# Two-layer modulated token mixer with gated convolutional feed-forward network

A Trainium2 kernel in Tile, and a series of changes to it. Each change is traced through the code, then its result is given.

The kernel runs two layers over six 128-token tiles, four latent and two context, and writes the latent rows. Tokens are normalised, transposed into feature-major `xT`, modulated with `modT`, and split into high and low F32R halves; `mm3` then forms each product from three matmuls. Each layer runs the mixers, an output projection with a post-norm, and a feed-forward part with a convolution between its two projections. TensorE accumulates in eight one-bank PSUM pools handed out by `bank` in rings or by number, while VectorE and ScalarE evacuate and normalise, GpSimd shares in the splits, and SyncE issues the loads. Tile derives the waits between accesses to its tiles from the order in which the code writes and reads them, and the modulation units are closures called directly or popped from `queue` by `fill`.

## The inputs

The reference program's inputs, by name, type and shape:

~~~text
x: float32 [1, 512, 1024]
c: float32 [1, 1024]
ctx: float32 [1, 256, 1024]
c_ctx: float32 [1024]
w_mod: float32 [2, 1024, 6144]
b_mod: float32 [2, 6144]
w_in: float32 [2, 1024, 2080]
gla_w_gate: float32 [2, 2, 16, 128]
gla_b_gate: float32 [2, 2, 128]
gla_norm_w: float32 [2, 256]
pool_w: float32 [2, 4, 64, 64]
pool_scale: float32 [2, 256]
sgu_w: float32 [2, 4, 128, 128]
sgu_b: float32 [2, 4, 128]
sgu_ln_w: float32 [2, 256]
sgu_ln_b: float32 [2, 256]
cm_conv_w: float32 [2, 31, 256]
cm_conv_b: float32 [2, 256]
cm_ln_w: float32 [2, 256]
cm_ln_b: float32 [2, 256]
w_out: float32 [2, 1024, 1024]
ffn_w_up: float32 [2, 1024, 5632]
ffn_conv_w: float32 [2, 3, 3, 5632]
ffn_w_down: float32 [2, 2816, 1024]
post_ln_w: float32 [2, 2, 1024]
post_ln_b: float32 [2, 2, 1024]
~~~

## The kernel

This version passes the check below. Parts that the changes do not touch are left out, as marked.

~~~python
from contextlib import ExitStack
import numpy as np
import concourse.bass as bass
import concourse.tile as tile
from concourse import mybir
from concourse._compat import with_exitstack
F32 = mybir.dt.float32
F32R = mybir.dt.float32r
I32 = mybir.dt.int32
AF = mybir.ActivationFunctionType
ALU = mybir.AluOpType
AX = mybir.AxisListType
PSUM = bass.MemoryType.PSUM
DRAM = bass.MemoryType.DRAM
D = 1024
KT = 8
LAT = 512
CTX = 256
TOK = LAT + CTX
NT = TOK // 128
DEPTH = 2
HID = 2816
NF = HID // 128
ALPHA = (2 * DEPTH) ** 0.25
EPS = 1e-6
QSCALE = 32 ** -0.5
ZPAD = 8
ZW = ZPAD + LAT + 2 * ZPAD + CTX + ZPAD
CPAD = 15
CW = CPAD + LAT + 2 * CPAD + CTX + CPAD
COUT = CW - 2 * CPAD
CCTX = LAT + 2 * CPAD
CONSTS = [("tri_f", 128), ("tri_b", 128), ("str_f", 128), ("str_b", 128),
          ("msk_f", 64), ("msk_b", 64), ("ones", 64), ("hm", 4), ("sel8", 8), ("iedge", 32), ("iw", 2), ("bmT", 64), ("sel", 4), ("bgT", 16), ("ident", 128)]
MIXW = [("sgu_b", 256), ("sgu_lnw", 2), ("sgu_lnb", 2), ("gla_n", 2), ("sgu_wT", 512),
# ... lines 36 to 42 left out
CO, NCONST = offsets(CONSTS)
MO, NMIX = offsets(MIXW)
KORD = (0, 1, 6, 7, 2, 3, 4, 5)
PAIRS = ((0, 1), (3, 4), (2, 5))
@with_exitstack
def kernel_body(
    ctx: ExitStack,
    tc: tile.TileContext,
    xin: bass.AP,
    cT: bass.AP,
    crow: bass.AP,
    wmod0: bass.AP,
    wmodR: bass.AP,
    wmodT: bass.AP,
    bmod: bass.AP,
    w_feat: bass.AP,
    w_tokA: bass.AP,
    w_tokB: bass.AP,
    w_out: bass.AP,
    w_up: bass.AP,
    w_down: bass.AP,
    mixw: bass.AP,
    convw: bass.AP,
    post_w: bass.AP,
    post_b: bass.AP,
    consts: bass.AP,
    out: bass.AP,
):
    nc = tc.nc
    V, S, G, PE = nc.vector, nc.scalar, nc.gpsimd, nc.tensor
    base = ctx.enter_context(tc.tile_pool(name="base", bufs=1))
    hpool = ctx.enter_context(tc.tile_pool(name="hpool", bufs=1))
    wst = ctx.enter_context(tc.tile_pool(name="wst", bufs=3))
    whi = ctx.enter_context(tc.tile_pool(name="whi", bufs=4))
    wlo = ctx.enter_context(tc.tile_pool(name="wlo", bufs=4))
    tiny = ctx.enter_context(tc.tile_pool(name="tiny", bufs=4))
    dram = ctx.enter_context(tc.tile_pool(name="dram", bufs=1, space=DRAM))
    pbank = [ctx.enter_context(tc.tile_pool(name=f"pb{i}", bufs=1, space=PSUM)) for i in range(8)]
    ring = {}
    def rings(**kw):
        for n, r in kw.items():
            ring[n] = [r, 0]
    def bank(name, pool="big"):
        if isinstance(pool, int):
            i = pool
        else:
            r, c = ring[pool]
            i = r[c % len(r)]
            ring[pool][1] += 1
        return pbank[i].tile([128, 512], F32, tag=f"pb{i}", name=name)
    cst = base.tile([128, NCONST], F32, name="cst")
    C = {n: cst[:, a:b] for n, (a, b) in CO.items()}
    ident = C["ident"]
    mskf = base.tile([128, 64], I32, name="mskf")
    mskb = base.tile([128, 64], I32, name="mskb")
    nhalf = base.tile([128, 8], F32, name="nhalf")
    V.memset(nhalf, -0.5)
    cvw = base.tile([128, DEPTH, 2 * NF, 9], F32, name="cvw")
    hl = [hpool.tile([128, LAT], F32R, name=f"hl{k}") for k in range(KT)]
    ll = [hpool.tile([128, LAT], F32R, name=f"ll{k}") for k in range(KT)]
    hc = [hpool.tile([128, CTX], F32R, name=f"hc{k}") for k in range(KT)]
    lc = [hpool.tile([128, CTX], F32R, name=f"lc{k}") for k in range(KT)]
# ... lines 105 to 110 left out
    def f(ap):
        return ap.bitcast(F32)
    def sub_lo(eng, lo, src, hi):
        eng.tensor_tensor(out=lo, in0=src, in1=f(hi), op=ALU.subtract)
    def load_st(src, n):
        st = wst.tile([128, 1024], F32, tag="st", name="st")
        dst = st[:, :n]
        if len(src.shape) == 3:
            dst = dst.rearrange("p (a c) -> p a c", a=src.shape[1])
        nc.sync.dma_start(out=dst, in_=src)
        return st
    def load_w(src, n, lo_eng=None, st=None):
        st = st or load_st(src, n)
        hi = whi.tile([128, 1024], F32R, tag="hi", name="hi")
        lo = wlo.tile([128, 1024], F32R, tag="lo", name="lo")
        S.activation(out=hi[:, :n], in_=st[:, :n], func=AF.Copy)
        if lo_eng is V:
            sub_lo(V, lo[:, :n], st[:, :n], hi[:, :n])
        else:
            for a, b in ((0, n // 2), (n // 2, n)):
                sub_lo(G, lo[:, a:b], st[:, a:b], hi[:, a:b])
        return hi, lo
    def mm3(ps, wh, wl, xh, xl, first, last, w_stationary=True):
        if w_stationary:
            PE.matmul(ps, wh, xh, start=first, stop=False)
            PE.matmul(ps, wh, xl, start=False, stop=False)
            PE.matmul(ps, wl, xh, start=False, stop=last)
        else:
            PE.matmul(ps, xh, wh, start=first, stop=False)
            PE.matmul(ps, xh, wl, start=False, stop=False)
            PE.matmul(ps, xl, wh, start=False, stop=last)
    def rstd(var, n, name, mul=1.0, pool=tiny):
        r = pool.tile([128, n], F32, tag=name, name=name, bufs=3)
# ... lines 144 to 146 left out
    def normalize(dst, src, name, pool=tiny):
        n = len(src)
        mv = pool.tile([128, n, 2], F32, tag=f"bmv_{name}0", name=f"bmv_{name}", bufs=2)
        for i, x in enumerate(src):
            w = x.shape[-1]
            nb = (w + 511) // 512
            st = pool.tile([128, 2, 6], F32, tag=f"bst_{name}", name=f"bst_{name}", bufs=2)
            for j in range(nb):
                V.bn_stats(out=st[:, j, :], in_=x[:, j * 512:min(w, (j + 1) * 512)])
            V.bn_aggr(out=mv[:, i], in_=st[:, :nb, :])
        r = rstd(mv[:, :n, 1], n, f"rs_{name}", pool=pool)
        for i, x in enumerate(src):
            V.tensor_scalar(out=dst[i], in0=x, scalar1=mv[:, i, 0:1], scalar2=r[:, i:i + 1],
                            op0=ALU.subtract, op1=ALU.mult)
    def stats(x, name):
        st = tiny.tile([128, 2, 6], F32, tag=f"bst_{name}", name=f"bst_{name}", bufs=2)
        for j in range(2):
            V.bn_stats(out=st[:, j, :], in_=x[:, j * 512:(j + 1) * 512])
        return moments(st, name)
    def moments(st, name):
        mv = tiny.tile([128, 2], F32, tag=f"bmv_{name}", name=f"bmv_{name}", bufs=2)
        V.bn_aggr(out=mv, in_=st)
        r = rstd(mv[:, 1:2], 1, f"rs_{name}")
        nm = tiny.tile([128, 1], F32, tag=f"nm_{name}", name=f"nm_{name}", bufs=2)
        V.scalar_tensor_tensor(out=nm, in0=mv[:, 0:1], scalar=-1.0, in1=r, op0=ALU.mult, op1=ALU.mult)
        return mv[:, 0:1], r[:, 0:1], nm[:, 0:1]
    scT = base.tile([128, KT, 32], F32, name="scT")
    scr = base.tile([128, KT, 2], F32, name="scr")
    V.memset(scT, 0.0)
    nc.sync.dma_start(out=scr, in_=cT)
    S.activation(out=scT[:, :, 0:2], in_=scr, func=AF.Silu)
    modT = {}
    behind = [None]
    gates_d = {}
    def mod_units(l, pi, ms, ring, pool):
        m = base.tile([128, 2, KT, 2], F32, name=f"modT{l}{pi}")
        modT[l, pi] = m
        def close(k, ps):
            row = ms.tile([128, 128], F32, tag="row", name="row", bufs=2)
            S.activation(out=row, in_=ps[:, :128], func=AF.Copy)
            PE.matmul(ps[:, 128:132], row, C["sel"], start=True, stop=True)
            bo = ((l * 2 + pi) * 2) * KT
            bt = C["bmT"][:, bo:bo + 2 * KT].rearrange("p (i k) -> p i k", i=2)[:, :, k:k + 1]
            V.tensor_tensor(out=m[:, :, k, :], in0=ps[:, 128:132].rearrange("p (i v) -> p i v", i=2),
                            in1=bt.to_broadcast([128, 2, 2]), op=ALU.add)
            V.tensor_scalar(out=m[:, 1, k, :], in0=m[:, 1, k, :], scalar1=1.0, scalar2=None, op0=ALU.add)
        def step(k):
            ps = bank("md", pool)
            st = ring.tile([128, 2, KT, 128], F32, tag="ms", name="ms")
            dma = nc.sync.dma_start(out=st, in_=wmod0[k].rearrange("p (i a c) -> p i a c", i=2, a=KT))
            behind[0] = dma.ins if hasattr(dma, "ins") else dma
            for a in range(KT):
                for ci in range(2):
                    r = 32 * (2 * ci + a % 2)
                    PE.matmul(ps[r:r + 32, :128], scT[:, a, :], st[:, ci, a, :], start=(a < 2), stop=(a >= KT - 2))
            close(k, ps)
        return [lambda k=k: step(k) for k in range(KT)]
    def row_units(l, pi, ms):
        hold = {}
        def step(c0, k):
            if c0 == 0 and k == 0:
                hold["ps"] = bank("mg", "md")
            ps = hold["ps"]
            st = ms.tile([128, 4, 256], F32, tag="ms", name="ms")
            nc.sync.dma_start(out=st, in_=wmodR[2 if l else pi - 1, c0 // 256, k].rearrange("p (j c) -> p j c", j=4))
            for j in range(4):
                PE.matmul(ps[32 * j:32 * j + 32, c0:c0 + 256], scT[:, k, :], st[:, j, :],
                          start=(k == 0), stop=(k == KT - 1))
            if c0 == 0 or k < KT - 1:
                return
            mr = ms.tile([128, 512], F32, tag="mr", name="mr", bufs=1)
            if pi == 2:
                nc.sync.dma_start(out=mr, in_=bmod[l])
                V.tensor_tensor(out=mr, in0=ps, in1=mr, op=ALU.add)
                g = dram.tile([4, 2, 512], F32, name=f"gates{l}")
                for j in range(4):
                    nc.sync.dma_start(out=g[j], in_=mr[32 * j:32 * j + 2, :])
                gates_d[l] = g
                return
            m = modT[l, pi]
            S.activation(out=mr, in_=ps, func=AF.Copy)
            for c in range(4):
                PE.matmul(ps[:, c * 8:c * 8 + 8], mr[:, c * 128:(c + 1) * 128], C["sel8"], start=True, stop=True)
            bo = ((l * 2 + pi) * 2) * KT
            bt = C["bmT"][:, bo:bo + 2 * KT].rearrange("p (i k) -> p i k", i=2)
            for c in range(4):
                V.tensor_tensor(out=m[:, :, c::4, :],
                                in0=ps[:, c * 8:c * 8 + 8].rearrange("p (i h v) -> p i h v", i=2, h=2),
                                in1=bt[:, :, c::4].unsqueeze(3).to_broadcast([128, 2, 2, 2]), op=ALU.add)
            V.tensor_scalar(out=m[:, 1], in0=m[:, 1], scalar1=1.0, scalar2=None, op0=ALU.add)
        if pi < 2:
            modT[l, pi] = base.tile([128, 2, KT, 2], F32, name=f"modT{l}{pi}")
        return [lambda c0=c0, k=k: step(c0, k) for c0 in (0, 256) for k in range(KT)]
    def dot_units(l, ms):
        sc = ms.tile([128, D], F32, name="scB", bufs=1)
        nc.sync.dma_start(out=sc, in_=crow[0].partition_broadcast(128))
        S.activation(out=sc, in_=sc, func=AF.Silu)
        ga = ms.tile([128, 2, KT], F32, name="ga", bufs=1)
        m = base.tile([128, 2, KT, 2], F32, name=f"modT{l}1")
        modT[l, 1] = m
        def dot(ch, k, dst):
            st = ms.tile([128, D], F32, tag="ms", name="ms")
            nc.sync.dma_start(out=st, in_=wmodT[ch, k])
            V.scalar_tensor_tensor(out=st, in0=st, scalar=1.0, in1=sc, op0=ALU.mult, op1=ALU.mult, accum_out=dst)
        def gate(i, k):
            dot(i, k, ga[:, i, k:k + 1])
            if (i, k) != (1, KT - 1):
                return
            V.tensor_tensor(out=ga, in0=ga, in1=C["bgT"].rearrange("p (i k) -> p i k", i=2), op=ALU.add)
            pt = bank("gaT", "md")
            PE.transpose(pt[:16, :128], ga.rearrange("p i k -> p (i k)"), ident)
            gr = ms.tile([16, 128], F32, name="gr", bufs=1)
            S.activation(out=gr, in_=pt[:16, :128], func=AF.Copy)
            g = dram.tile([16, 128], F32, name=f"gates{l}")
            nc.sync.dma_start(out=g, in_=gr)
            gates_d[l] = g.rearrange("(i h c) p -> (i h) (c p)", i=2, h=2).unsqueeze(1)
        def feat(i, k):
            dot(2 + i, k, m[:, i, k, 0:1])
            if (i, k) != (1, KT - 1):
                return
            bo = ((l * 2 + 1) * 2) * KT
            bt = C["bmT"][:, bo:bo + 2 * KT].rearrange("p (i k) -> p i k", i=2)
            V.tensor_tensor(out=m[:, :, :, 0], in0=m[:, :, :, 0], in1=bt, op=ALU.add)
            V.tensor_scalar(out=m[:, 1, :, 0], in0=m[:, 1, :, 0], scalar1=1.0, scalar2=None, op0=ALU.add)
        return [lambda f=f, i=i, k=k: f(i, k) for f in (gate, feat) for i in range(2) for k in range(KT)]
    queue = []
    def fill(n):
        with tc.issue_after(behind[0]):
            for _ in range(min(n, len(queue))):
                queue.pop(0)()
    def to_hT(xh, t0, m, work, bufs=2):
        v = 0 if t0 < 4 else 1
        n = len(xh)
        for kk in range(0, KT, 2):
# ... lines 281 to 285 left out
            for k in (kk, kk + 1):
                src = pt[:, (k - kk) * 256:(k - kk) * 256 + n * 128]
                ht = work.tile([128, 256], F32, tag="ht", name="ht", bufs=bufs)
# ... lines 289 to 297 left out
    def src_x(l, t):
        if l == 0:
            return xin[t * 128:(t + 1) * 128, :]
        return xd[t]
    def post_ln(l, i, grp, ps, work, gates, w, b, xsrc, done):
        z = {}
        for t in grp:
            z[t] = work.tile([128, D], F32, tag="z", name="z", bufs=3 if i else 4)
# ... lines 306 to 313 left out
    def norms(l, i, grp, z, work, w, b, done):
        pend = []
        for t in grp:
# ... lines 317 to 325 left out
            d = dram.tile([128, D], F32, name=f"x{l}_{i}_{t}")
            nc.sync.dma_start(out=d, in_=z[t])
            xd[t] = d
            xh = work.tile([128, D], F32, tag="xh", name="xh", bufs=2 if i else 3)
# ... lines 330 to 338 left out
    def ln_consts(l, i, work):
        w = work.tile([128, D], F32, tag="w", name="lnw", bufs=1)
        b = work.tile([128, D], F32, tag="b", name="lnb", bufs=1)
        nc.sync.dma_start(out=w, in_=post_w[l, i].partition_broadcast(128))
        nc.sync.dma_start(out=b, in_=post_b[l, i].partition_broadcast(128))
        return w, b
    def gate_get(l, i, work):
        have = {}
        def get(t):
            v = 0 if t < 4 else 1
            if have.get("v") != v:
                g = work.tile([128, D], F32, tag="g", name="g", bufs=1)
                for h in range(2):
                    nc.sync.dma_start(out=g[:, h * 512:(h + 1) * 512],
                                      in_=gates_d[l][2 * i + h, v].partition_broadcast(128))
                have.update(v=v, g=g)
            return have["g"]
        return get
# ... lines 357 to 362 left out
    def mixers(l, ms=None, pre=()):
# ... lines 364 to 367 left out
        order_t = [*range(nt)]
        es = ExitStack()
        keep = es.enter_context(tc.tile_pool(name=f"keep{l}", bufs=1))
        mx = es.enter_context(tc.tile_pool(name=f"mx{l}", bufs=1))
        def slot(name, w=TOK, pool=None):
            return (pool or mx).tile([128, w], F32, name=name)
        mw = keep.tile([128, NMIX], F32, name="mw")
        nc.sync.dma_start(out=mw, in_=mixw[l])
        M = {n: mw[:, a:b] for n, (a, b) in MO.items()}
        cmw5 = keep.tile([128, 62], F32, name="cmw5")
        V.tensor_scalar(out=cmw5, in0=M["cmw"], scalar1=0.5, scalar2=None, op0=ALU.mult)
        half = keep.tile([128, 3, 2], F32, name="half")
        for i, n in enumerate(("gla_n", "cmlnw", "cmlnb")):
            V.tensor_scalar(out=half[:, i], in0=M[n], scalar1=0.5, scalar2=None, op0=ALU.mult)
        def feat_halves(ids):
            ws = [load_w(w_feat[l, i], D) for i in ids]
            ps = [bank(f"fl{i}") for i in ids]
            for c0, c1 in ((0, 256), (256, 512)):
                for (hi, lo), pl in zip(ws, ps):
                    for k in range(KT):
                        w = slice(k * 128, (k + 1) * 128)
                        mm3(pl[:, c0:c1], hi[:, w], lo[:, w], hl[k][:, c0:c1], ll[k][:, c0:c1], k == 0, k == KT - 1)
            return [(pl, None) for pl in ps]
        def feat(i, ctx_too):
            hi, lo = load_w(w_feat[l, i], D)
            fill(3)
            pl = bank(f"fl{i}")
            pc = bank(f"fc{i}") if ctx_too else None
            for k in range(KT):
                w = slice(k * 128, (k + 1) * 128)
                mm3(pl, hi[:, w], lo[:, w], hl[k], ll[k], k == 0, k == KT - 1)
            if ctx_too:
                for k in range(KT):
                    w = slice(k * 128, (k + 1) * 128)
                    mm3(pc[:, :CTX], hi[:, w], lo[:, w], hc[k], lc[k], k == 0, k == KT - 1)
            return pl, pc
        def evac(dst, pl, pc, func=AF.Copy, off=0, coff=LAT, **kw):
            S.activation(out=dst[:, off:off + LAT], in_=pl, func=func, **kw)
            if pc is not None:
                S.activation(out=dst[:, coff:coff + CTX], in_=pc[:, :CTX], func=func, **kw)
        def tok(src, n, passes, lo_eng=None, pre=()):
            ps, ws = {}, []
            for pi, (tiles, pool) in enumerate(passes):
                for t in tiles:
                    ps[t] = bank(f"tk{t}", pool[t])
                for k2 in range(KT // 2):
                    if pi == 0:
                        ws.append(load_w(src[l, k2], 2 * n, lo_eng, pre[k2] if k2 < len(pre) else None))
                        fill(3)
                    hi, lo = ws[k2]
                    for kk in range(2):
                        k = 2 * k2 + kk
                        s = slice(kk * n, (kk + 1) * n)
                        for t in tiles:
                            xh, xl = hcol(k, t)
                            mm3(ps[t][:, :n], hi[:, s], lo[:, s], xh, xl, k == 0, k == KT - 1, False)
            return ps
# ... lines 425 to 428 left out
        g = mx.tile([128, NT, 256], F32, name="g")
        zo = 3 * ZPAD + LAT
        def conv_in():
            early = None if full else feat_halves(range(4))
            for i in range(2):
                gl, gc = feat(2 * i, full) if full else early[2 * i]
                evac(acc[i], gl, gc, AF.Tanh, scale=0.5)
                al, ac = feat(2 * i + 1, full) if full else early[2 * i + 1]
                c = cy[i]
                G.memset(c, 0.0)
                V.scalar_tensor_tensor(out=c[:, CPAD:CPAD + LAT], in0=acc[i][:, :LAT], scalar=1.0, in1=al,
                                       op0=ALU.add, op1=ALU.mult)
                if full:
                    o = CPAD + CCTX
                    V.scalar_tensor_tensor(out=c[:, o:o + CTX], in0=acc[i][:, LAT:TOK], scalar=1.0,
                                           in1=ac[:, :CTX], op0=ALU.add, op1=ALU.mult)
        if not full:
            conv_in()
        pa = tok(w_tokA, 288, [(range(NT), {t: "big" if t < 4 else "sm" for t in range(NT)})], V if full else G, pre)
        if full:
            with tc.issue_after(behind[0]):
                nc.sync.dma_start(out=cvw, in_=convw)
            queue.extend(row_units(0, 2, ms) + row_units(0, 1, ms))
        lowt = mx.tile([128, NT, 32], F32, name="lowt")
        v_ = mx.tile([128, NT, 256], F32, name="v")
        for t in range(NT):
            V.tensor_copy(out=lowt[:, t], in_=pa[t][:, 0:32])
            S.activation(out=v_[:, t], in_=pa[t][:, 32:288], func=AF.Copy)
        lowT = tmp2[:64, :TOK]
        V.memset(lowT, 0.0)
        V.memset(lowT[32:33, :], 1.0)
        for t0, n in ((0, 4), (4, 2)):
            pt = bank("lowp", "sm")
            for i in range(n):
                PE.transpose(pt[:32, i * 128:(i + 1) * 128], lowt[:, t0 + i], ident)
# ... lines 464 to 520 left out
        Sst = mx.tile([128, 2, 64, 12], F32, name="Sst")
# ... lines 522 to 546 left out
        sgb = keep.tile([128, 2, 128], F32, name="sgb")
# ... lines 548 to 555 left out
        af = mx.tile([128, 4, 64], F32, name="af")
        bf = mx.tile([128, 4, 64], F32, name="bf")
        V.memset(af, 0.0)
        V.memset(bf, 0.0)
        A = g.rearrange("p t (h e) -> p t h e", h=4)
        for t in order_t:
            ap = bank("A", "sm")
            for d in range(2):
                qb = mx.tile([128, 4, 128], F32, tag="qb", name="qb", bufs=2)
# ... lines 565 to 576 left out
        ss = mx.tile([128, NT, 4], F32, name="ss")
        o_ = [ki[i // 3][:, (i % 3) * 256:(i % 3) * 256 + 256] for i in range(NT)]
        for t in order_t:
            po = bank("o", "sm")
            for c in range(2):
# ... lines 582 to 584 left out
                for d in range(2):
# ... lines 586 to 588 left out
                    sb = mx.tile([128, 4, 64], F32, tag="sb", name="sb", bufs=2)
# ... lines 590 to 598 left out
            sq = mx.tile([128, 256], F32, tag="sq", name="sq", bufs=1)
# ... lines 600 to 616 left out
        def pool_mix(p):
            z = zs[p]
            G.memset(z, 0.0)
            evac(z, *feat(8 + p, full), off=ZPAD, coff=zo)
            up = slice(64, 128)
            add(tmp, z, 1, 0, 1)
            if p == 0:
                add(tmp2, tmp, 1, 1, 2, up)
            else:
                add(tmp2, tmp, 1, 1, 2)
                add(tmp, tmp2, 2, 2, 4)
                add(tmp2, tmp, 4, 4, 8, up)
            for si, (n, o) in enumerate(((LAT, ZPAD), (CTX, zo))[:2 if full else 1]):
                for rows, sr in ((slice(0, 64), tmp), (up, tmp2)):
                    ends = sr[rows, o:o + n].rearrange("p (a b) -> p a b", b=8)[:, ::n // 8 - 1, :]
                    ie = C["iedge"][rows, p * 16:p * 16 + 16].rearrange("p (a b) -> p a b", a=2)
                    G.tensor_tensor(out=ends, in0=ends, in1=ie, op=ALU.mult)
                    V.scalar_tensor_tensor(out=z[rows, o:o + n], in0=sr[rows, o:o + n],
                                           scalar=C["iw"][rows, p:p + 1], in1=z[rows, o:o + n],
                                           op0=ALU.mult, op1=ALU.subtract)
        for p in range(2):
            pool_mix(p)
        lat_p = (range(4), {t: "big" for t in range(4)})
        ctx_p = (range(4, 6), {t: "big" for t in range(4, 6)})
        pb = tok(w_tokB, 512, [ctx_p, lat_p] if full else [lat_p])
        r_ = mx.tile([128, NT, 256], F32, name="r")
        vg = mx.tile([128, NT, 256], F32, name="vg")
        for t0, n in spans:
            for t in range(t0, t0 + n):
                S.activation(out=vg[:, t], in_=pb[t][:, 256:512], func=AF.Gelu_apprx_tanh)
            for t in range(t0, t0 + n):
                S.activation(out=r_[:, t], in_=pb[t][:, 0:256], func=AF.Tanh, scale=0.5)
                V.scalar_tensor_tensor(out=r_[:, t], in0=r_[:, t], scalar=1.0, in1=pb[t][:, 0:256],
                                       op0=ALU.add, op1=ALU.mult)
        rings(**({"big": [2, 3], "sc": [4, 5]} if full else {"big": [4, 5], "sc": [0, 1]}))
        normalize([vg[:, t] for t in range(nt)], [vg[:, t] for t in range(nt)], "sgu", mx)
        for p in range(2):
            z = zs[p]
            for n, o in ((LAT, ZPAD), (CTX, zo))[:2 if full else 1]:
                pt = bank("pw", "sc")
                PE.matmul(pt[:, :n], M["pool_w"][:, p * 128:(p + 1) * 128], z[:, o:o + n], start=True, stop=True)
                S.activation(out=z[:, o:o + n], in_=pt[:, :n], func=AF.Copy, scale=M["pscale"][:, p:p + 1])
        yc = acc
        for t0 in order_t[::2]:
# ... lines 661 to 666 left out
            yn = keep.tile([128, 2, 256], F32, tag="yn", name="yn", bufs=1)
# ... lines 668 to 680 left out
        for t0 in order_t[::2]:
            rs = rstd(ss[:, t0:t0 + 2].rearrange("p a b -> p (a b)"), 8, "rsg", 1.0 / 64.0, mx)
            yr = mx.tile([128, 2, 256], F32, tag="yr", name="yr")
# ... lines 684 to 727 left out
    def out_proj(l, groups, pb):
        with tc.tile_pool(name=f"ln1_{l}", bufs=2) as work, \
                tc.tile_pool(name=f"wo{l}", bufs=1, side="right") as wres:
            rings(sm=[6, 7] if l else [0, 1])
            ws = {}
            for i, k in enumerate(KORD):
                src = w_out[l, k * 128:(k + 1) * 128, :]
                if i < 2:
                    ws[k] = load_w(src, D)
                    continue
                st = load_st(src, D)
                hi = wres.tile([128, D], F32R, name=f"wh{k}")
                lo = wres.tile([128, D], F32R, name=f"wl{k}")
                S.activation(out=hi, in_=st, func=AF.Copy)
                sub_lo(V if k % 2 else G, lo, st, hi)
                ws[k] = (hi, lo)
            w, b = ln_consts(l, 0, work)
            gates = gate_get(l, 0, work)
            for grp in groups:
                ps = {t: (bank("y0", pb[t][0]), bank("y1", pb[t][1])) for t in grp}
                for ks, tiles in stagger(KORD, grp, KT):
                    for k in ks:
                        hi, lo = ws[k]
                        for t in tiles:
                            xh, xl = hcol(k, t)
                            for h in range(2):
                                s = slice(h * 512, (h + 1) * 512)
                                mm3(ps[t][h], hi[:, s], lo[:, s], xh, xl, k == KORD[0], k == KORD[-1], False)
                for _ in post_ln(l, 0, grp, ps, work, gates, w, b, lambda t: src_x(l, t), modT[l, 1]):
                    pass
    def ffn_up(l, gT, conv):
        full = l == 0
        n = TOK if full else LAT
        def mm(ps, wt, xh, xl):
            hi, lo = wt
            for k in range(KT):
                w = slice(k * 128, (k + 1) * 128)
                mm3(ps, hi[:, w], lo[:, w], xh[k], xl[k], k == 0, k == KT - 1)
        def part(x, c0, c1):
            return [t[:, c0:c1] for t in x]
        def taps(ct, pl, pc):
            a = conv.tile([128, n], F32, tag="acc", name="acc", bufs=5)
# ... lines 770 to 776 left out
            for tap in (1, 7, 3, 5, 0, 2, 6, 8):
# ... lines 778 to 781 left out
                if tap == 1 and not full:
                    p = conv.tile([128, 448], F32, tag="side", name="side", bufs=5)
# ... lines 784 to 792 left out
            return a, steps, side
        def finish(i, pa, pg):
            (aa, sa, pa), (ag, sg, pg) = taps(i, *pa), taps(NF + i, *pg)
            for s in range(len(sa)):
                for d, u, w in (sa[s], sg[s]):
                    V.scalar_tensor_tensor(out=d, in0=u, scalar=w, in1=d, op0=ALU.mult, op1=ALU.add)
            for d, p in [x for x in (pg, pa) if x]:
                G.tensor_tensor(out=d, in0=d, in1=p, op=ALU.add)
            S.activation(out=ag[:, :n], in_=ag[:, :n], func=AF.Silu)
            G.tensor_tensor(out=gT[i][:, :n], in0=ag[:, :n], in1=aa[:, :n], op=ALU.mult)
# ... lines 803 to 835 left out
    def ffn_down(l, gT, gs, groups, pb):
        with tc.tile_pool(name=f"ln2_{l}", bufs=2) as work:
            rings(sm=[6, 7])
            w, b = ln_consts(l, 1, work)
            gates = gate_get(l, 1, work)
            late = iter(())
            for grp in groups:
                ps = {t: (bank("f0", pb[t][0]), bank("f1", pb[t][1])) for t in grp}
                ops = {}
                for ks, tiles in stagger(range(NF), grp, 2):
                    for k in ks:
                        if k not in ops:
                            hi, lo = load_w(w_down[l, k * 128:(k + 1) * 128, :], D, V if k % 2 else G)
                            parts = {}
                            for t in grp[::2]:
                                src = gT[k][:, t * 128:(t + 2) * 128]
                                gh = gs.tile([128, 256], F32R, tag="gh", name="gh")
                                glo = gs.tile([128, 256], F32R, tag="gl", name="gl")
                                V.tensor_copy(out=gh, in_=src)
                                sub_lo(G, glo, src, gh)
                                for j in range(2):
                                    parts[t + j] = gh[:, j * 128:(j + 1) * 128], glo[:, j * 128:(j + 1) * 128]
                            ops[k] = (hi, lo, parts)
                        hi, lo, parts = ops[k]
                        for t in tiles:
                            for h in range(2):
                                s = slice(h * 512, (h + 1) * 512)
                                mm3(ps[t][h], hi[:, s], lo[:, s], *parts[t], k == 0, k == NF - 1, False)
                        if k % 2 and tiles == grp:
                            next(late, None)
                for _ in late:
                    pass
                late = post_ln(l, 1, grp, ps, work, gates, w, b, lambda t: xd[t], modT[l + 1, 0])
            for _ in late:
                pass
    def ffn_down_last(l, gT, pb):
        tiles = range(4)
        with tc.tile_pool(name="ln2_last", bufs=1) as work, tc.tile_pool(name="gs_last", bufs=8) as gs:
            w, b = ln_consts(l, 1, work)
            g = gate_get(l, 1, work)(0)
            z, st = {}, {}
            def finish(t):
                mean, r, nm = moments(st[t], "p")
                x, c = z[t], slice(768, D)
                V.scalar_tensor_tensor(out=x[:, :768], in0=x[:, :768], scalar=mean, in1=w[:, :768],
                                       op0=ALU.subtract, op1=ALU.mult)
                S.activation(out=x[:, c], in_=x[:, c], func=AF.Identity, scale=r, bias=nm)
                V.scalar_tensor_tensor(out=x[:, :768], in0=x[:, :768], scalar=r, in1=b[:, :768],
                                       op0=ALU.mult, op1=ALU.add)
                G.tensor_tensor(out=x[:, c], in0=x[:, c], in1=w[:, c], op=ALU.mult)
                G.tensor_tensor(out=x[:, c], in0=x[:, c], in1=b[:, c], op=ALU.add)
                for c in (c, slice(0, 768)):
                    nc.sync.dma_start(out=out[t * 128:(t + 1) * 128, c], in_=x[:, c])
            for t in tiles:
                z[t] = work.tile([128, D], F32, name=f"z{t}")
                nc.sync.dma_start(out=z[t], in_=xd[t])
                st[t] = work.tile([128, 2, 6], F32, name=f"zst{t}")
            for h in range(2):
                s = slice(h * 512, (h + 1) * 512)
                ps = [bank("f", pb[t][h]) for t in tiles]
                ops = {}
                def mm(k, t):
                    if k not in ops:
                        if k % 2 == 0:
                            src = w_down[l, k * 128:(k + 2) * 128, s].rearrange("(a p) c -> p a c", p=128)
                            ops["w"] = load_w(src, D)
                        hi, lo = (x[:, (k % 2) * 512:(k % 2) * 512 + 512] for x in ops["w"])
                        gh = gs.tile([128, LAT], F32R, tag="gh", name="gh")
                        gl = gs.tile([128, LAT], F32R, tag="gl", name="gl")
                        V.tensor_copy(out=gh, in_=gT[k][:, :LAT])
                        sub_lo(V, gl, gT[k][:, :LAT], gh)
                        ops[k] = (hi, lo, gh, gl)
                    hi, lo, gh, gl = ops[k]
                    c = slice(t * 128, (t + 1) * 128)
                    mm3(ps[t], hi, lo, gh[:, c], gl[:, c], k == 0, k == NF - 1, False)
                for ks, ts in stagger(range(NF), tiles, 8):
                    for k in ks:
                        for t in ts:
                            mm(k, t)
                for t in tiles:
                    V.tensor_tensor(out=ps[t], in0=ps[t], in1=g[:, s], op=ALU.mult)
                    V.scalar_tensor_tensor(out=z[t][:, s], in0=z[t][:, s], scalar=ALPHA, in1=ps[t],
                                           op0=ALU.mult, op1=ALU.add)
                    V.bn_stats(out=st[t][:, h, :], in_=z[t][:, s])
                    if h == 0:
                        continue
                    if t:
                        finish(t - 1)
            finish(3)
    rings(big=[2, 3, 4, 5, 0, 1], sm=[6, 7])
    with tc.tile_pool(name="msA", bufs=2) as ms:
        with tc.tile_pool(name="in0", bufs=1) as work, tc.tile_pool(name="ms0", bufs=5) as work_ms:
            xT = [work.tile([128, TOK], F32, name=f"xT{k}") for k in range(KT)]
            units = mod_units(0, 0, ms, work_ms, "sm")
            for t0, n in ((0, 4), (4, 2)):
                xt = [work.tile([128, D], F32, name=f"x{t0 + i}") for i in range(n)]
                for i in range(n):
                    nc.sync.dma_start(out=xt[i], in_=xin[(t0 + i) * 128:(t0 + i + 1) * 128, :])
                    if t0 + i == 1:
                        c0 = CO["bmT"][0]
                        nc.sync.dma_start(out=cst[:, c0:], in_=consts[:, c0:])
                        units[0]()
                for i in range(n):
                    normalize([xt[i]], [xt[i]], "m")
                for k in range(KT):
                    pt = bank("xT")
                    for i in range(n):
                        PE.transpose(pt[:, i * 128:(i + 1) * 128], xt[i][:, k * 128:(k + 1) * 128], ident)
                    S.activation(out=xT[k][:, t0 * 128:(t0 + n) * 128], in_=pt[:, :n * 128], func=AF.Copy)
                if t0 == 0:
                    units[1]()
                    pre = [load_st(w_tokA[0, 0], 576)]
                    nc.sync.dma_start(out=cst[:, :c0], in_=consts[:, :c0])
            for k in range(KT):
                if k > 1:
                    units[k]()
                if k in (2, 4):
                    pre.append(load_st(w_tokA[0, k // 2], 576))
                m = modT[0, 0]
                for v, (t0, n) in enumerate(((0, 4), (4, 2))):
# ... lines 956 to 958 left out
                    hi, lo = hcol(k, t0, n)
                    S.activation(out=hi, in_=x, func=AF.Copy)
                    sub_lo(V if k % 2 else G, lo, x, hi)
        V.tensor_copy(out=mskf, in_=C["msk_f"])
        V.tensor_copy(out=mskb, in_=C["msk_b"])
        rings(big=[2, 3, 4, 5], sm=[0, 1, 6], md=[7])
        mixers(0, ms, pre)
    for l in range(DEPTH):
        if l:
            rings(big=[4, 5, 0, 1], sm=[6, 7, 2, 3])
            mixers(l)
        if l == 0:
            out_proj(l, [(0, 1), (4, 5), (2,), (3,)], {0: (2, 3), 1: (4, 5), 4: (6, 7), 5: (2, 3), 2: (4, 5), 3: (6, 7)})
        else:
            out_proj(l, [(0, 1), (2,), (3,)], [(1, 4), (2, 3), (0, 5), (1, 4)])
        with tc.tile_pool(name=f"gT{l}", bufs=1, side="right") as gp, \
                tc.tile_pool(name=f"gs{l}", bufs=3, side="right") as gs:
            gT = [gp.tile([128, TOK if l == 0 else LAT], F32, name=f"gT{i}") for i in range(NF)]
            with ExitStack() as es:
                conv = es.enter_context(tc.tile_pool(name=f"conv{l}", bufs=2))
                if l + 1 < DEPTH:
                    ms = es.enter_context(tc.tile_pool(name="msB", bufs=3))
                    rows, dots = row_units(l + 1, 0, ms), dot_units(l + 1, ms)
                    for i in range(8):
                        queue.extend(dots[4 * i:4 * i + 4] + rows[2 * i:2 * i + 2])
                if l == 0:
                    rings(sm=[0, 1], big=[2, 3, 4, 5, 6], md=[7])
                else:
                    rings(big=[2, 3, 0, 5, 1, 4])
                ffn_up(l, gT, conv)
            if l == 0:
                ffn_down(l, gT, gs, [(0, 1, 2, 3), (4, 5)], {0: (0, 1), 1: (2, 3), 2: (4, 5), 3: (6, 7), 4: (0, 1), 5: (2, 3)})
            else:
                ffn_down_last(l, gT, [(0, 1), (5, 4), (6, 2), (7, 3)])
def _prepare(x, c, ctx, c_ctx, w_mod, b_mod, w_in, gla_w_gate, gla_b_gate, gla_norm_w, pool_w, pool_scale,
             sgu_w, sgu_b, sgu_ln_w, sgu_ln_b, cm_conv_w, cm_conv_b, cm_ln_w, cm_ln_b, w_out, ffn_w_up,
             ffn_conv_w, ffn_w_down, post_ln_w, post_ln_b):
    z = np.zeros
    a = {}
    a["xin"] = np.concatenate([x[0], ctx[0]], 0)
    a["cT"] = np.stack([c[0], c_ctx], -1).reshape(KT, 128, 2).transpose(1, 0, 2)
    w0 = w_mod.reshape(DEPTH, KT, 128, 6, D)
    a["wmod0"] = (w0[0][:, :, list(PAIRS[0])].reshape(KT, 128, 2, KT, 128).transpose(3, 1, 2, 0, 4)
                  .reshape(KT, 128, 2 * KT * 128))
    a["wmodR"] = np.stack([w0[l][:, :, list(PAIRS[pi])].reshape(KT, 128, 2, 2, 2, 256).transpose(4, 0, 1, 2, 3, 5)
                           .reshape(2, KT, 128, 1024) for l, pi in ((0, 1), (0, 2), (1, 0))])
    a["crow"] = c
    a["wmodT"] = w_mod[1].reshape(D, 6, KT, 128).transpose(1, 2, 3, 0)[[2, 5, 3, 4]]
    bm = z((DEPTH, 128, 512), np.float32)
    for j in range(4):
        o = PAIRS[2][j // 2] * D + (j % 2) * 512
        bm[:, 32 * j:32 * j + 2] = b_mod[:, None, o:o + 512]
    a["bmod"] = bm
    q0, k0, v0, r0, low0, zb0, u0, vc0, ca0, cg0 = 0, 128, 256, 512, 768, 800, 1056, 1312, 1568, 1824
    fcols = [cg0, ca0, cg0 + 128, ca0 + 128, k0, q0, u0, u0 + 128, zb0, zb0 + 128]
    def kmajor(w, n):
        return w.reshape(DEPTH, KT, 128, -1, n).transpose(0, 3, 2, 1, 4).reshape(DEPTH, -1, 128, KT * n)
    a["w_feat"] = np.concatenate([kmajor(w_in[:, :, o:o + 128], 128) for o in fcols], 1)
    def tokw(parts):
        w = np.concatenate([w_in[:, :, s:e] for s, e in parts], -1)
# ... lines 1019 to 1026 left out
    def put(name, arr):
        s, e = MO[name]
        mw[:, :arr.shape[1], s:e] = arr.reshape(DEPTH, arr.shape[1], e - s)
    def feat(v):
        return v.reshape(DEPTH, -1, 128).transpose(0, 2, 1)
# ... lines 1032 to 1067 left out
    cv = {
# ... lines 1069 to 1074 left out
        "msk_b": (i[:, None] % 64) >= t64,
        "ones": np.ones((128, 64)),
        "hm": (i[:, None] // 32) == np.arange(4)[None, :],
        "sel": ((i[:, None] // 64) * 2 + i[:, None] % 32 == np.arange(4)[None, :]) & (i[:, None] % 32 < 2),
        "sel8": (i[:, None] // 32 * 2 + i[:, None] % 32 == np.arange(8)[None, :]) & (i[:, None] % 32 < 2),
        "iedge": iedge,
        "iw": iw,
        "bgT": b_mod[1].reshape(6, KT, 128)[[2, 5]].transpose(2, 0, 1).reshape(128, 16),
        "bmT": b_mod.reshape(DEPTH, 6, KT, 128)[:, [0, 1, 3, 4]].transpose(3, 0, 1, 2).reshape(128, 64),
    }
    for n, (s, e) in CO.items():
        cs[:, s:e] = cv[n]
    a["consts"] = cs
    return a
_ORDER = ["xin", "cT", "crow", "wmod0", "wmodR", "wmodT", "bmod", "w_feat", "w_tokA", "w_tokB", "w_out", "w_up", "w_down", "mixw", "convw",
          "post_w", "post_b", "consts"]
def kernel(**inputs):
    import concourse.bacc as _bacc
    import concourse.tile as _tile
    from concourse.bass_utils import run_bass_kernel_spmd as _run
    prep = _prepare(**{k: np.asarray(v) for k, v in inputs.items()})
    nc = _bacc.Bacc("TRN2", target_bir_lowering=False, num_devices=1)
    arrays, args = {}, []
    for name in _ORDER:
        arr = np.ascontiguousarray(prep[name])
        arrays[f"in_{name}"] = arr
        args.append(nc.dram_tensor(f"in_{name}", arr.shape, mybir.dt.from_np(arr.dtype), kind="ExternalInput").ap())
    args.append(nc.dram_tensor("out_x", (LAT, D), F32, kind="ExternalOutput").ap())
    with _tile.TileContext(nc, schedule_with_timeline_sim=True) as tc:
        kernel_body(tc, *args)
    r = _run(nc, [arrays], core_ids=[0])
    return r.results[0]["out_x"].reshape(1, LAT, D)
~~~

## The check

Each version is built for the chip and then run in the instruction-level simulator with its race detector on. The run must end, and the outputs must be finite and agree with the reference within bounds. A version can fail by a data race (a PSUM bank conflict among them), a semaphore race, a deadlock, NaN or inf, wrong values, a read of memory that it has not written, or a refusal by the build. The simulator fills memory that was never written with NaN and refuses most reads of bytes that still belong to an earlier tile. Tile gives a tile its slot at its first write; tiles of one tag take their slots in the order in which the code first writes them, while other ready work may be reordered; a deadlock over slots is found when the kernel is built.

## Change 1, to the kernel above

~~~diff
--- before.py
+++ after.py
@@ -51,8 +51,7 @@
     xin: bass.AP,
     cT: bass.AP,
     crow: bass.AP,
-    wmod0: bass.AP,
-    wmodR: bass.AP,
+    wmod: bass.AP,
     wmodT: bass.AP,
     bmod: bass.AP,
     w_feat: bass.AP,
@@ -178,7 +177,8 @@
     modT = {}
     behind = [None]
     gates_d = {}
-    def mod_units(l, pi, ms, ring, pool):
+    def mod_units(l, pi, ms, ring=None, na=4, pool="md"):
+        ring = ring or ms
         m = base.tile([128, 2, KT, 2], F32, name=f"modT{l}{pi}")
         modT[l, pi] = m
         def close(k, ps):
@@ -190,17 +190,24 @@
             V.tensor_tensor(out=m[:, :, k, :], in0=ps[:, 128:132].rearrange("p (i v) -> p i v", i=2),
                             in1=bt.to_broadcast([128, 2, 2]), op=ALU.add)
             V.tensor_scalar(out=m[:, 1, k, :], in0=m[:, 1, k, :], scalar1=1.0, scalar2=None, op0=ALU.add)
-        def step(k):
-            ps = bank("md", pool)
-            st = ring.tile([128, 2, KT, 128], F32, tag="ms", name="ms")
-            dma = nc.sync.dma_start(out=st, in_=wmod0[k].rearrange("p (i a c) -> p i a c", i=2, a=KT))
-            behind[0] = dma.ins if hasattr(dma, "ins") else dma
-            for a in range(KT):
-                for ci in range(2):
-                    r = 32 * (2 * ci + a % 2)
-                    PE.matmul(ps[r:r + 32, :128], scT[:, a, :], st[:, ci, a, :], start=(a < 2), stop=(a >= KT - 2))
-            close(k, ps)
-        return [lambda k=k: step(k) for k in range(KT)]
+        hold = {}
+        def step(k, ci, a0, na):
+            if ci == 0 and a0 == 0:
+                hold["ps"] = bank("md", pool)
+            ps, ch = hold["ps"], PAIRS[pi][ci]
+            st = ring.tile([128, na, 128], F32, tag="ms", name="ms")
+            c0 = ch * D + k * 128
+            dma = nc.sync.dma_start(out=st, in_=wmod[l, a0 * 128:(a0 + na) * 128, c0:c0 + 128].rearrange(
+                "(a p) c -> p a c", p=128))
+            if (l, pi) == (0, 0):
+                behind[0] = dma.ins if hasattr(dma, "ins") else dma
+            for a in range(a0, a0 + na):
+                r = 32 * (2 * ci + a % 2)
+                PE.matmul(ps[r:r + 32, :128], scT[:, a, :], st[:, a - a0, :], start=(a < 2), stop=(a >= KT - 2))
+            if ci == 1 and a0 + na == KT:
+                close(k, ps)
+        return [lambda k=k, ci=ci, a0=a0: step(k, ci, a0, na)
+                for k in range(KT) for ci in range(2) for a0 in range(0, KT, na)]
     def row_units(l, pi, ms):
         hold = {}
         def step(c0, k):
@@ -208,7 +215,10 @@
                 hold["ps"] = bank("mg", "md")
             ps = hold["ps"]
             st = ms.tile([128, 4, 256], F32, tag="ms", name="ms")
-            nc.sync.dma_start(out=st, in_=wmodR[2 if l else pi - 1, c0 // 256, k].rearrange("p (j c) -> p j c", j=4))
+            for i in range(2):
+                o = PAIRS[pi][i] * D + c0
+                nc.sync.dma_start(out=st[:, 2 * i:2 * i + 2, :], in_=wmod[l, k * 128:(k + 1) * 128, o:o + D // 2 + 256]
+                                  .rearrange("p (a c) -> p a c", c=256)[:, ::2, :])
             for j in range(4):
                 PE.matmul(ps[32 * j:32 * j + 32, c0:c0 + 256], scT[:, k, :], st[:, j, :],
                           start=(k == 0), stop=(k == KT - 1))
@@ -924,17 +934,16 @@
             finish(3)
     rings(big=[2, 3, 4, 5, 0, 1], sm=[6, 7])
     with tc.tile_pool(name="msA", bufs=2) as ms:
-        with tc.tile_pool(name="in0", bufs=1) as work, tc.tile_pool(name="ms0", bufs=5) as work_ms:
+        with tc.tile_pool(name="in0", bufs=1) as work, tc.tile_pool(name="ms0", bufs=11) as work_ms:
             xT = [work.tile([128, TOK], F32, name=f"xT{k}") for k in range(KT)]
-            units = mod_units(0, 0, ms, work_ms, "sm")
+            units = mod_units(0, 0, ms, work_ms, KT, "sm")
             for t0, n in ((0, 4), (4, 2)):
                 xt = [work.tile([128, D], F32, name=f"x{t0 + i}") for i in range(n)]
                 for i in range(n):
                     nc.sync.dma_start(out=xt[i], in_=xin[(t0 + i) * 128:(t0 + i + 1) * 128, :])
-                    if t0 + i == 1:
-                        c0 = CO["bmT"][0]
-                        nc.sync.dma_start(out=cst[:, c0:], in_=consts[:, c0:])
-                        units[0]()
+                if t0 == 0:
+                    c0 = CO["bmT"][0]
+                    nc.sync.dma_start(out=cst[:, c0:], in_=consts[:, c0:])
                 for i in range(n):
                     normalize([xt[i]], [xt[i]], "m")
                 for k in range(KT):
@@ -943,12 +952,14 @@
                         PE.transpose(pt[:, i * 128:(i + 1) * 128], xt[i][:, k * 128:(k + 1) * 128], ident)
                     S.activation(out=xT[k][:, t0 * 128:(t0 + n) * 128], in_=pt[:, :n * 128], func=AF.Copy)
                 if t0 == 0:
-                    units[1]()
+                    for u in units[:2]:
+                        u()
                     pre = [load_st(w_tokA[0, 0], 576)]
                     nc.sync.dma_start(out=cst[:, :c0], in_=consts[:, :c0])
             for k in range(KT):
-                if k > 1:
-                    units[k]()
+                if k:
+                    units[2 * k]()
+                    units[2 * k + 1]()
                 if k in (2, 4):
                     pre.append(load_st(w_tokA[0, k // 2], 576))
                 m = modT[0, 0]
@@ -997,11 +1008,7 @@
     a = {}
     a["xin"] = np.concatenate([x[0], ctx[0]], 0)
     a["cT"] = np.stack([c[0], c_ctx], -1).reshape(KT, 128, 2).transpose(1, 0, 2)
-    w0 = w_mod.reshape(DEPTH, KT, 128, 6, D)
-    a["wmod0"] = (w0[0][:, :, list(PAIRS[0])].reshape(KT, 128, 2, KT, 128).transpose(3, 1, 2, 0, 4)
-                  .reshape(KT, 128, 2 * KT * 128))
-    a["wmodR"] = np.stack([w0[l][:, :, list(PAIRS[pi])].reshape(KT, 128, 2, 2, 2, 256).transpose(4, 0, 1, 2, 3, 5)
-                           .reshape(2, KT, 128, 1024) for l, pi in ((0, 1), (0, 2), (1, 0))])
+    a["wmod"] = w_mod
     a["crow"] = c
     a["wmodT"] = w_mod[1].reshape(D, 6, KT, 128).transpose(1, 2, 3, 0)[[2, 5, 3, 4]]
     bm = z((DEPTH, 128, 512), np.float32)
@@ -1086,7 +1093,7 @@
         cs[:, s:e] = cv[n]
     a["consts"] = cs
     return a
-_ORDER = ["xin", "cT", "crow", "wmod0", "wmodR", "wmodT", "bmod", "w_feat", "w_tokA", "w_tokB", "w_out", "w_up", "w_down", "mixw", "convw",
+_ORDER = ["xin", "cT", "crow", "wmod", "wmodT", "bmod", "w_feat", "w_tokA", "w_tokB", "w_out", "w_up", "w_down", "mixw", "convw",
           "post_w", "post_b", "consts"]
 def kernel(**inputs):
     import concourse.bacc as _bacc
~~~

The change replaces the pre-arranged inputs `wmod0` and `wmodR` with the raw `wmod`, splits each `mod_units` step in two, and moves the first unit and constant load later. Two things are to be checked: whether the strided reads in `row_units` put the columns each matmul expects into `st`, and whether both units of each `k` run, sharing `hold["ps"]`, before `modT[0, 0]` is read at `k`.

In `row_units` the matmul for `j` reads `st[:, j, :]`. For each `i` the load covers 768 columns from `o = PAIRS[pi][i] * D + c0`. Cut into blocks of 256, `[:, ::2, :]` keeps blocks 0 and 2, which are columns `c0` and `512 + c0` of that chunk. They land at `j = 2 * i` and `2 * i + 1`, the order in which `bmod` is filled. The furthest end is 5120 + 256 + 768 = 6144, the width of six chunks, so the columns are right and in bounds.

With `na = KT`, `units[2 * k]` takes a bank into `hold["ps"]` and fills rows 0-63. `units[2 * k + 1]` fills rows 64-127 and calls `close(k, ps)`. The Trainium skill's PSUM page says a starting matmul clears accumulation bits only in the quadrants it writes, so the second half leaves the first intact.

`units[:2]` run at `t0 == 0`, after the load of `cst[:, c0:]`. Passes 1 to 7 each call their own pair, with no other unit between, ahead of `m = modT[0, 0]`. All eight slices are written before their read.

Verdict: it passes the check.

Result: the version passed the check.

## Change 2, to the kernel above

~~~diff
--- before.py
+++ after.py
@@ -927,25 +927,28 @@
         with tc.tile_pool(name="in0", bufs=1) as work, tc.tile_pool(name="ms0", bufs=5) as work_ms:
             xT = [work.tile([128, TOK], F32, name=f"xT{k}") for k in range(KT)]
             units = mod_units(0, 0, ms, work_ms, "sm")
+            xt = [work.tile([128, D], F32, name=f"x{t}") for t in range(NT)]
+            for t in range(NT):
+                nc.sync.dma_start(out=xt[t], in_=xin[t * 128:(t + 1) * 128, :])
+                if t == 1:
+                    c0 = CO["bmT"][0]
+                    nc.sync.dma_start(out=cst[:, c0:], in_=consts[:, c0:])
+                    units[0]()
+            units[1]()
+            pre = [load_st(w_tokA[0, 0], 576)]
+            nc.sync.dma_start(out=cst[:, :c0], in_=consts[:, :c0])
             for t0, n in ((0, 4), (4, 2)):
-                xt = [work.tile([128, D], F32, name=f"x{t0 + i}") for i in range(n)]
-                for i in range(n):
-                    nc.sync.dma_start(out=xt[i], in_=xin[(t0 + i) * 128:(t0 + i + 1) * 128, :])
-                    if t0 + i == 1:
-                        c0 = CO["bmT"][0]
-                        nc.sync.dma_start(out=cst[:, c0:], in_=consts[:, c0:])
-                        units[0]()
-                for i in range(n):
-                    normalize([xt[i]], [xt[i]], "m")
+                for t in range(t0, t0 + n):
+                    if t % 2:
+                        _, r, nm = stats(xt[t], "m")
+                        S.activation(out=xt[t], in_=xt[t], func=AF.Identity, scale=r, bias=nm)
+                    else:
+                        normalize([xt[t]], [xt[t]], "m")
                 for k in range(KT):
                     pt = bank("xT")
                     for i in range(n):
-                        PE.transpose(pt[:, i * 128:(i + 1) * 128], xt[i][:, k * 128:(k + 1) * 128], ident)
+                        PE.transpose(pt[:, i * 128:(i + 1) * 128], xt[t0 + i][:, k * 128:(k + 1) * 128], ident)
                     S.activation(out=xT[k][:, t0 * 128:(t0 + n) * 128], in_=pt[:, :n * 128], func=AF.Copy)
-                if t0 == 0:
-                    units[1]()
-                    pre = [load_st(w_tokA[0, 0], 576)]
-                    nc.sync.dma_start(out=cst[:, :c0], in_=consts[:, :c0])
             for k in range(KT):
                 if k > 1:
                     units[k]()
~~~

The change issues all six `xin` loads, the constant loads and the first two modulation units ahead of the normalisation loop, and normalises odd token tiles on ScalarE through `stats`. Two things are to be checked: whether `scale=r` and `bias=nm` give the same result as `normalize` within the slots of the shared `tiny` tags, and whether each transpose reads the `xt` tile of its own token block.

`normalize` computes `(x - mean) * r`. In `moments`, `nm` is `mean * -1.0 * r`, and the activation with `AF.Identity` computes `r * x + nm`, which is the same expression up to rounding. Both paths run two `bn_stats` of 512 columns and aggregate them. Their shared tags agree in shape: `bst_m` is `[128, 2, 6]` with two slots, and `rs_m` is `[128, 1]` with three. The mean tiles use separate tags, `bmv_m0` and `bmv_m`, and in this loop `nm_m` serves only tiles 1, 3 and 5 from two slots. Each slot's last reader belongs to its own token tile and needs no later tile, so every reuse can proceed.

`xt` now holds six tiles, `x0` to `x5`. The transpose reads `xt[t0 + i]` into columns `i * 128` of `pt`, which is copied to `xT[k]` from column `t0 * 128`. The second pass therefore reads tiles 4 and 5 into columns 512 to 767.

The load of `cst[:, c0:]` precedes `units[0]()` and every transpose, and units 0 and 1 still precede the loop over `k`.

Verdict: it passes the check.

Result: the version passed the check.

## Change 3, on top of change 1

~~~diff
--- before.py
+++ after.py
@@ -957,9 +957,8 @@
                     pre = [load_st(w_tokA[0, 0], 576)]
                     nc.sync.dma_start(out=cst[:, :c0], in_=consts[:, :c0])
             for k in range(KT):
-                if k:
-                    units[2 * k]()
-                    units[2 * k + 1]()
+                if k > 1:
+                    units[k]()
                 if k in (2, 4):
                     pre.append(load_st(w_tokA[0, k // 2], 576))
                 m = modT[0, 0]
~~~

The change makes the loop over `k` call the single entry `units[k]` for `k > 1`, in place of `units[2 * k]` and `units[2 * k + 1]` for every nonzero `k`. Two things are to be checked: whether the entries called write every `k` slice of `modT[0, 0]` before it is read, and whether each `hold["ps"]` bank receives both `ci` halves before `close` reads it.

With `na = KT`, `mod_units` returns 16 entries; entry `j` has `k = j // 2` and `ci = j % 2`. Only `ci == 1` entries call `close`, the writer of `m[:, :, k, :]`. Entries 0 and 1 run at `t0 == 0` and close slice 0. The loop now calls entries 2 to 7, one per pass from pass 2 on.

Pass 1 calls nothing and then takes `m = modT[0, 0]` for feature block 1. Slice 1 is closed by entry 3, in pass 3. Slices 2 and 3 are closed in passes 5 and 7, and slices 4 to 7 never, because entries 8 to 15 are not called. Tile derives waits from earlier writes, and pass 1 has no earlier write of slice 1 to wait for.

For the banks, entries 2 and 3 run in successive passes with no unit between, so `hold["ps"]` still names the same bank; pairs 4, 5 and 6, 7 do likewise. Each `close` that runs sees both halves. The failure is the modulation tile itself: pass 1 reads slice 1 of `modT[0, 0]` while its bytes are still unwritten.

Verdict: it reads memory that it has not written, or goes out of bounds.

Result: the version read memory that it had not written, or went out of bounds.

~~~text
RuntimeError: Attempt to read data for sbuf tensor modT00_159 (id: 53) accessed memory that's uninitialized
~~~

## Change 4, to the kernel above

~~~diff
--- before.py
+++ after.py
@@ -932,9 +932,10 @@
                 for i in range(n):
                     nc.sync.dma_start(out=xt[i], in_=xin[(t0 + i) * 128:(t0 + i + 1) * 128, :])
                     if t0 + i == 1:
-                        c0 = CO["bmT"][0]
-                        nc.sync.dma_start(out=cst[:, c0:], in_=consts[:, c0:])
                         units[0]()
+                if t0 == 0:
+                    c0 = CO["bmT"][0]
+                    nc.sync.dma_start(out=cst[:, c0:], in_=consts[:, c0:])
                 for i in range(n):
                     normalize([xt[i]], [xt[i]], "m")
                 for k in range(KT):
~~~

The change calls `units[0]()` after the second `xin` load, as before, but moves the load of `cst[:, c0:]` to after the fourth. Two things are to be checked: whether the `sel` and `bmT` columns of `cst` are written before `close` in `units[0]` reads them, and whether the `ident` columns are written before the first `PE.transpose` into `pt` reads them.

`units[0]()` is `step(0)`, which ends in `close(0, ps)`. There `PE.matmul(ps[:, 128:132], row, C["sel"], start=True, stop=True)` reads the `sel` columns, and the next lines read `bt` from `C["bmT"]`. `C` is made of slices of `cst`, and `CONSTS` ends with `bmT`, `sel`, `bgT`, `ident`, so all four lie in `cst[:, c0:]`.

The call is made at `t0 + i == 1`, when the code has loaded two `xin` tiles and written nothing to `cst`. The load of `cst[:, c0:]` now follows the whole inner loop, after `i` has reached 3, and that of `cst[:, :c0]` is later still. Tile builds waits from accesses in the order the code makes them. The matmul on `sel` therefore has no writer to wait for, and the load becomes a later write that must stay behind this read.

The `ident` columns arrive with that load, ahead of `normalize` and the first `PE.transpose`, so the transposes are ordered after it. The matmul in `close` comes before both and reads `cst` unwritten.

Verdict: it reads memory that it has not written, or goes out of bounds.

Result: the version read memory that it had not written, or went out of bounds.

~~~text
RuntimeError: Attempt to read data for sbuf tensor cst_99 (id: 6) accessed memory that's uninitialized
~~~

## Change 5, to the kernel above

~~~diff
--- before.py
+++ after.py
@@ -931,10 +931,9 @@
                 xt = [work.tile([128, D], F32, name=f"x{t0 + i}") for i in range(n)]
                 for i in range(n):
                     nc.sync.dma_start(out=xt[i], in_=xin[(t0 + i) * 128:(t0 + i + 1) * 128, :])
-                    if t0 + i == 1:
-                        c0 = CO["bmT"][0]
-                        nc.sync.dma_start(out=cst[:, c0:], in_=consts[:, c0:])
-                        units[0]()
+                if t0 == 0:
+                    c0 = CO["bmT"][0]
+                    nc.sync.dma_start(out=cst[:, c0:], in_=consts[:, c0:])
                 for i in range(n):
                     normalize([xt[i]], [xt[i]], "m")
                 for k in range(KT):
~~~

The change moves the load of `cst[:, c0:]` from after the second `xin` load to after the fourth, and removes the `units[0]()` call beside it. Two things are to be checked: whether every `k` slice of `modT[0, 0]` is written by some unit before the loop over `k` reads it, and whether the `cst` columns from `c0` on are loaded before the first transpose and `close` read them.

`mod_units(0, 0, ms, work_ms, "sm")` returns eight entries, and `units[k]` runs `step(k)`, whose `close(k, ps)` writes `m[:, :, k, :]`. No other code writes `modT[0, 0]`: the calls of `row_units` and `dot_units` fill the entries for `0, 1`, `1, 0` and `1, 1`. After the diff the calls left are `units[1]()` at `t0 == 0` and `units[k]()` under `if k > 1`. These cover slices 1 to 7. Slice 0 has no writer.

The first pass of the loop over `k` has `k = 0`, calls no unit, and takes `m = modT[0, 0]` to modulate feature block 0. The tile comes from `base` under its own name, with no earlier write to that slice, so Tile has no write to make the read wait for.

The load of `cst[:, c0:]` now follows the fourth `xin` load. It still precedes `normalize`, the transposes that read `ident`, and `units[1]()`, whose `close` reads `sel` and `bmT`, so these columns are in time. Slice 0 of the modulation tile is read at `k = 0` without ever having been written.

Verdict: it reads memory that it has not written, or goes out of bounds.

Result: the version read memory that it had not written, or went out of bounds.

~~~text
RuntimeError: Attempt to read data for sbuf tensor modT00_159 (id: 53) accessed memory that's uninitialized
~~~

## Change 6, on top of change 2

~~~diff
--- before.py
+++ after.py
@@ -129,6 +129,27 @@
         else:
             for a, b in ((0, n // 2), (n // 2, n)):
                 sub_lo(G, lo[:, a:b], st[:, a:b], hi[:, a:b])
+        return hi, lo
+    split = {}
+    def split_units(srcs, ms):
+        def step(key, src, n):
+            st = ms.tile([128, 1024], F32, tag="ms", name="ms")
+            hi = ms.tile([128, 1024], F32R, tag="sh", name="sh", bufs=1)
+            d = [dram.tile([128, n], F32, name=f"w{p}_{key[0]}{key[1]}") for p in "hl"]
+            nc.sync.dma_start(out=st[:, :n], in_=src)
+            S.activation(out=hi[:, :n], in_=st[:, :n], func=AF.Copy)
+            lo = st.bitcast(F32R)
+            for a, b in ((0, n // 2), (n // 2, n)):
+                sub_lo(G, lo[:, a:b], st[:, a:b], hi[:, a:b])
+            nc.sync.dma_start(out=d[0], in_=f(hi[:, :n]))
+            nc.sync.dma_start(out=d[1], in_=st[:, :n])
+            split[key] = d
+        return [lambda x=x: step(*x) for x in srcs]
+    def load_split(key, n):
+        hi = whi.tile([128, 1024], F32R, tag="hi", name="hi")
+        lo = wlo.tile([128, 1024], F32R, tag="lo", name="lo")
+        for t, d in zip((hi, lo), split[key]):
+            nc.sync.dma_start(out=f(t[:, :n]), in_=d)
         return hi, lo
     def mm3(ps, wh, wl, xh, xl, first, last, w_stationary=True):
         if w_stationary:
@@ -380,7 +401,7 @@
         for i, n in enumerate(("gla_n", "cmlnw", "cmlnb")):
             V.tensor_scalar(out=half[:, i], in0=M[n], scalar1=0.5, scalar2=None, op0=ALU.mult)
         def feat_halves(ids):
-            ws = [load_w(w_feat[l, i], D) for i in ids]
+            ws = [load_split(("f", i), D) for i in ids]
             ps = [bank(f"fl{i}") for i in ids]
             for c0, c1 in ((0, 256), (256, 512)):
                 for (hi, lo), pl in zip(ws, ps):
@@ -389,7 +410,7 @@
                         mm3(pl[:, c0:c1], hi[:, w], lo[:, w], hl[k][:, c0:c1], ll[k][:, c0:c1], k == 0, k == KT - 1)
             return [(pl, None) for pl in ps]
         def feat(i, ctx_too):
-            hi, lo = load_w(w_feat[l, i], D)
+            hi, lo = load_w(w_feat[l, i], D) if full else load_split(("f", i), D)
             fill(3)
             pl = bank(f"fl{i}")
             pc = bank(f"fc{i}") if ctx_too else None
@@ -405,14 +426,15 @@
             S.activation(out=dst[:, off:off + LAT], in_=pl, func=func, **kw)
             if pc is not None:
                 S.activation(out=dst[:, coff:coff + CTX], in_=pc[:, :CTX], func=func, **kw)
-        def tok(src, n, passes, lo_eng=None, pre=()):
+        def tok(name, src, n, passes, lo_eng=None, pre=()):
             ps, ws = {}, []
             for pi, (tiles, pool) in enumerate(passes):
                 for t in tiles:
                     ps[t] = bank(f"tk{t}", pool[t])
                 for k2 in range(KT // 2):
                     if pi == 0:
-                        ws.append(load_w(src[l, k2], 2 * n, lo_eng, pre[k2] if k2 < len(pre) else None))
+                        ws.append(load_w(src[l, k2], 2 * n, lo_eng, pre[k2] if k2 < len(pre) else None) if full
+                                  else load_split((name, k2), 2 * n))
                         fill(3)
                     hi, lo = ws[k2]
                     for kk in range(2):
@@ -444,7 +466,7 @@
                                            in1=ac[:, :CTX], op0=ALU.add, op1=ALU.mult)
         if not full:
             conv_in()
-        pa = tok(w_tokA, 288, [(range(NT), {t: "big" if t < 4 else "sm" for t in range(NT)})], V if full else G, pre)
+        pa = tok("a", w_tokA, 288, [(range(NT), {t: "big" if t < 4 else "sm" for t in range(NT)})], V if full else G, pre)
         if full:
             with tc.issue_after(behind[0]):
                 nc.sync.dma_start(out=cvw, in_=convw)
@@ -638,7 +660,7 @@
             pool_mix(p)
         lat_p = (range(4), {t: "big" for t in range(4)})
         ctx_p = (range(4, 6), {t: "big" for t in range(4, 6)})
-        pb = tok(w_tokB, 512, [ctx_p, lat_p] if full else [lat_p])
+        pb = tok("b", w_tokB, 512, [ctx_p, lat_p] if full else [lat_p])
         r_ = mx.tile([128, NT, 256], F32, name="r")
         vg = mx.tile([128, NT, 256], F32, name="vg")
         for t0, n in spans:
@@ -947,8 +969,12 @@
                 for k in range(KT):
                     pt = bank("xT")
                     for i in range(n):
-                        PE.transpose(pt[:, i * 128:(i + 1) * 128], xt[t0 + i][:, k * 128:(k + 1) * 128], ident)
+                        PE.transpose(pt[:, i * 128:(i + 1) * 128], xt[i][:, k * 128:(k + 1) * 128], ident)
                     S.activation(out=xT[k][:, t0 * 128:(t0 + n) * 128], in_=pt[:, :n * 128], func=AF.Copy)
+                if t0 == 0:
+                    units[1]()
+                    pre = [load_st(w_tokA[0, 0], 576)]
+                    nc.sync.dma_start(out=cst[:, :c0], in_=consts[:, :c0])
             for k in range(KT):
                 if k > 1:
                     units[k]()
@@ -974,22 +1000,27 @@
             out_proj(l, [(0, 1), (4, 5), (2,), (3,)], {0: (2, 3), 1: (4, 5), 4: (6, 7), 5: (2, 3), 2: (4, 5), 3: (6, 7)})
         else:
             out_proj(l, [(0, 1), (2,), (3,)], [(1, 4), (2, 3), (0, 5), (1, 4)])
-        with tc.tile_pool(name=f"gT{l}", bufs=1, side="right") as gp, \
-                tc.tile_pool(name=f"gs{l}", bufs=3, side="right") as gs:
+        with tc.tile_pool(name=f"gT{l}", bufs=1, side="right") as gp, ExitStack() as late:
             gT = [gp.tile([128, TOK if l == 0 else LAT], F32, name=f"gT{i}") for i in range(NF)]
             with ExitStack() as es:
                 conv = es.enter_context(tc.tile_pool(name=f"conv{l}", bufs=2))
                 if l + 1 < DEPTH:
                     ms = es.enter_context(tc.tile_pool(name="msB", bufs=3))
                     rows, dots = row_units(l + 1, 0, ms), dot_units(l + 1, ms)
+                    sp = split_units([(("f", i), w_feat[l + 1, i], D) for i in range(10)]
+                                     + [(("a", k), w_tokA[l + 1, k], 576) for k in range(4)]
+                                     + [(("b", k), w_tokB[l + 1, k], 1024) for k in range(4)], ms)
                     for i in range(8):
                         queue.extend(dots[4 * i:4 * i + 4] + rows[2 * i:2 * i + 2])
+                        for _ in range(2 if i < 7 else 4):
+                            queue.insert(len(queue) - 3, sp.pop(0))
                 if l == 0:
                     rings(sm=[0, 1], big=[2, 3, 4, 5, 6], md=[7])
                 else:
                     rings(big=[2, 3, 0, 5, 1, 4])
                 ffn_up(l, gT, conv)
             if l == 0:
+                gs = late.enter_context(tc.tile_pool(name=f"gs{l}", bufs=3, side="right"))
                 ffn_down(l, gT, gs, [(0, 1, 2, 3), (4, 5)], {0: (0, 1), 1: (2, 3), 2: (4, 5), 3: (6, 7), 4: (0, 1), 5: (2, 3)})
             else:
                 ffn_down_last(l, gT, [(0, 1), (5, 4), (6, 2), (7, 3)])
~~~

The change splits second-layer mixer weights into DRAM halves during the first layer's `ffn_up`, reloads them with `load_split`, opens `gs` later, and edits the opening transpose loop. Two things are to be checked: whether `xt[i]` names the token tile that belongs at `t0 + i` in both passes, and whether every `split[key]` is filled by a queued unit before `load_split` looks it up.

In the version it starts from, `xt` is one list of six tiles, `x0` to `x5`, built ahead of the loop over `t0`. The transpose now reads `xt[i]`. In the first pass `t0` is 0 and `i` equals the token tile. In the second, `t0 = 4` and `n = 2`, so `i` is 0 and 1. Latent tiles 0 and 1 are transposed and copied to `xT[k][:, 512:768]`, the context columns; tiles 4 and 5 are normalised and never transposed.

The loop over `k` turns those columns into the context halves from `hcol`. `tok` projects `range(NT)` tiles even in layer 1, where only latent tiles are produced, so false context features enter the latent output. All bytes are written and ordered; only the numbers are wrong.

The split lists hold 10 + 4 + 4 = 18 units, and the loop inserts 7 * 2 + 4 = 18. Each goes three places from the end, so all stand ahead of the final `rows` unit that completes `modT[1, 0]`, and `fill` pops from the front. The repeated `units[1]()` and `cst` load rewrite identical values. The context block alone is corrupted.

Verdict: it gives wrong values.

Result: the version gave wrong values.

~~~text
output 0 (1, 512, 1024): relative error 1.944e-01 (under 2e-2 is asked for); farthest at (0, 15, 67): -5.233684539794922 for 0.2702255845069885
~~~
